# A change to a kernel

A Trainium2 kernel in raw Bass. Each change is traced through the code before it is run; then its result is given, and at the end why.

## The inputs

From the reference program:

~~~python
D_MODEL = 1024
BATCH = 1
SEQ = 256
DEPTH = 2
CHUNK = 64
Q_BLOCK = 128
SSD_HEADS = 16
SSD_HEAD_DIM = 64
SSD_INNER = SSD_HEADS * SSD_HEAD_DIM
SSD_GROUPS = 2
SSD_STATE = 128
SSD_CONV = 4
SSD_CONV_DIM = SSD_INNER + 2 * SSD_GROUPS * SSD_STATE
SB_HEADS = 8
SB_HEAD_DIM = 64
SB_WIDTH = SB_HEADS * SB_HEAD_DIM
MLA_HEADS = 8
MLA_Q_RANK = 256
MLA_KV_RANK = 128
MLA_NOPE = 64
MLA_ROPE = 32
MLA_V = 64
ROPE_THETA = 10000.0
FOX_HEADS = 8
FOX_HEAD_DIM = 64
FOX_WIDTH = FOX_HEADS * FOX_HEAD_DIM
EVEN_IN = SSD_INNER + SSD_CONV_DIM + SSD_HEADS + 3 * SB_WIDTH
EVEN_OUT = SSD_INNER + SB_WIDTH
ODD_IN = MLA_Q_RANK + MLA_KV_RANK + MLA_ROPE + 3 * FOX_WIDTH + FOX_HEADS
ODD_OUT = MLA_HEADS * MLA_V + FOX_WIDTH
MOE_GROUPS = 4
MOE_EXPERTS_PER_GROUP = 4
MOE_EXPERTS = MOE_GROUPS * MOE_EXPERTS_PER_GROUP
MOE_TOP_K = 2
MOE_FF = 256
DEEPNORM_ALPHA = (2.0 * DEPTH) ** 0.25
DEEPNORM_BETA = (8.0 * DEPTH) ** -0.25
LN_EPS = 1e-5
RMS_EPS = 1e-6
N_EVEN = (DEPTH + 1) // 2
def setup_inputs(seed=0):
    out = dict(first_inputs(seed))
    for name, value in second_inputs(seed + 1).items():
        if name != "x":
            out[name + "_2"] = value
    return out
def setup_inputs(seed=0):
    import zlib
    import numpy as np
    out = dict(_drawn_inputs(seed))
    spreads = {}
    factors = {'ev_d_skip': 6.202,
     'ev_norm_g': 2.96,
     'od_q_norm_g': 8.0,
     'od_kv_norm_g': 8.0,
     'moe_b_group': 8.0,
     'moe_b_expert': 4.306,
     'l1_da_q_norm_2': 3.183,
     'l1_da_k_norm_2': 3.714,
     'l1_da_lambda_q1_2': 2.964,
     'l1_da_lambda_q2_2': 3.185,
     'l1_da_subln_2': 3.279,
     'l1_moe_norm_2': 3.969}
    for name, (base, spread) in spreads.items():
        noise = np.random.default_rng([zlib.crc32(name.encode()), seed]).standard_normal(out[name].shape)
        drawn = base * np.exp(spread * noise) if base else spread * noise
        out[name] = __import__('jax').numpy.asarray(drawn.astype(out[name].dtype))
    for name, factor in factors.items():
        out[name] = (out[name] * factor).astype(out[name].dtype)
    return out
~~~

## The kernel

This version passes the check below. Parts that the changes do not touch are left out, as marked.

~~~python
import math
import numpy as np
import concourse.bass as bass
from concourse import mybir
F32 = mybir.dt.float32
F32R = mybir.dt.float32r
I32 = mybir.dt.int32
ALU = mybir.AluOpType
ACT = mybir.ActivationFunctionType
AX = mybir.AxisListType.X
P = 128
D = 1024
S = 256
T = S // P
DC = D // P
SSD_H, SSD_P, SSD_G, SSD_N = 16, 64, 2, 128
# ... lines 17 to 21 left out
HD = 64
SB_W = SB_H * HD
# ... lines 24 to 32 left out
DA_H = 8
ROT = 16
BLK = 256
# ... lines 36 to 42 left out
PW = 4096
PSLOTS = 2
# ... lines 45 to 50 left out
def piece_plan():
# ... lines 52 to 79 left out
    da = [(("q", "k", "v")[i // 2], "tok", columns("l1_da_w_qkv_2", 512 * i, 512 * (i + 1)), 512) for i in (0, 2, 4, 1, 3, 5)]
    da_out = [rows("l1_da_w_out_2", k) for k in range(2)]
# ... lines 82 to 108 left out
def parameter_array(inputs):
# ... lines 110 to 114 left out
    parts = {
# ... lines 116 to 123 left out
        "subln": np.tile(np.tile(inputs["l1_da_subln_2"], 4).reshape(P, 4), (1, 2)), "tables": shape_tables().reshape(T, P, 40).transpose(1, 0, 2),
# ... lines 125 to 130 left out
        parts[name] = inputs[name]
    return np.concatenate([np.ascontiguousarray(parts[name]).reshape(P, -1) for name, _ in PARAMETERS], axis=1)
def build(nc, w, out):
    sems = {}
    def sem(name):
        if name not in sems:
            sems[name] = nc.alloc_semaphore(name)
        return sems[name]
# ... lines 139 to 148 left out
    pieces_at = nc.sbuf_base - 4 * PSLOTS * PW
# ... lines 150 to 158 left out
    ARENA = 22312
    SMALL = 896
    arena = sb("arena", [P, ARENA])
    arena_at = nc.sbuf_base - 4 * ARENA
    small = sb("small", [P, SMALL])
    psum = [nc.alloc_psum_tensor(f"bank{i}", [P, 512], F32).ap() for i in range(8)]
    par, par_at = {}, 0
# ... lines 166 to 169 left out
        par[name] = ap if len(shape) == 1 else ap.rearrange("p (a b) -> p a b", a=shape[0])
# ... lines 171 to 178 left out
    even_out, odd_out, sg_out, da_out = (outs[t] for t in ("ev", "od", "sg", "da"))
# ... lines 180 to 186 left out
    def piece_ap(n):
        shape = piece_list[n][4]
        return piece_flat(n) if len(shape) == 1 else piece_flat(n).rearrange("p (a b) -> p a b", a=shape[0])
    FIRST_P, FIRST_O, PHASE, MIXER = {}, {}, {}, {}
# ... lines 191 to 204 left out
    TILES = [slice(j * P, (j + 1) * P) for j in range(T)]
# ... lines 206 to 217 left out
            released[n] = ("out_piece", FIRST_O[t] - MIXER[t] + k + 1) if k + 1 < len(outs) else ("out_tile", T * (MIXER[t] + 1))
# ... lines 219 to 221 left out
    def piece_wait(eng, n):
        eng.wait_ge(sem(f"piece_landed{n % PSLOTS}"), 32 * (n // PSLOTS + n % PSLOTS))
# ... lines 224 to 230 left out
    V = nc.vector
    arena_used = []
    def minus_abs(dst, x):
        return V.scalar_tensor_tensor(out=dst, in0=x, scalar=-1.0, in1=x, op0=ALU.mult, op1=ALU.min)
# ... lines 235 to 249 left out
    def parts_at(name, at, *shape):
        return nc.alloc_sbuf_tensor_at(name, [P] + list(shape), F32R, offset=at).ap()
# ... lines 252 to 254 left out
        at = small_at[0]
# ... lines 256 to 263 left out
    def over(ap, axis, n):
        a = ap.unsqueeze(axis)
        shape = list(a.shape)
        shape[axis] = n
        return a.to_broadcast(shape)
# ... lines 269 to 286 left out
        vlink(V.bn_aggr(out=moments[:, j, :], in_=stats[:, j]))
# ... lines 288 to 295 left out
        vlink(V.scalar_tensor_tensor(out=h[:, j, :], in0=h[:, j, :], scalar=moments[:, j, 0:1], in1=norm_vec[:, 0:D],
                                     op0=ALU.subtract, op1=ALU.mult))
    def layer_norm_end(j):
        root_wait_vector()
        vlink(V.scalar_tensor_tensor(out=h[:, j, :], in0=h[:, j, :], scalar=rstd[:, j:j + 1], in1=norm_vec[:, D:2 * D],
                                     op0=ALU.mult, op1=ALU.add), sem("h_ready"))
    def rms_begin(j):
        tile_moments(j)
        vlink(V.scalar_tensor_tensor(out=sq[:, j:j + 1], in0=moments[:, j, 0:1], scalar=moments[:, j, 0:1],
                                     in1=moments[:, j, 1:2], op0=ALU.mult, op1=ALU.add))
# ... lines 306 to 336 left out
    def x_lo_tile_vector(t, j):
        for b in range(2):
            V.wait_ge(sem("x_hi_ready"), 4 * MIXER[t] + 2 * j + b + 1)
            cs = slice(4 * b, 4 * b + 4)
            V.tensor_tensor(xm_lo[:, cs, TILES[j]], turned(t, j, b) if t == "od" else xT[:, cs, TILES[j]],
                            xm_hi[:, cs, TILES[j]].bitcast(F32), ALU.subtract).then_inc(sem("x_split"), 1)
    def x_hi_tiles_scalar(act, t):
        for j in range(T):
            for b in range(2):
                cs = slice(4 * b, 4 * b + 4)
# ... lines 347 to 352 left out
    def three_products(bank, a, b, start, stop):
        (a_hi, a_lo), (b_hi, b_lo) = a, b
        nc.tensor.matmul(bank, a_lo, b_hi, start=start, stop=False)
        nc.tensor.matmul(bank, a_hi, b_lo, start=False, stop=False)
        return nc.tensor.matmul(bank, a_hi, b_hi, start=False, stop=stop)
    pj_hi, pj_lo = parts_at("pj_hi", ffw_gu_at, DC, 512), parts_at("pj_lo", ffw_gu_at + 4 * DC * 512, DC, 512)
    xm_hi, xm_lo = parts_at("xm_hi", ffw_d_at, DC, S), parts_at("xm_lo", ffw_d_at + 4 * DC * S, DC, S)
    PLANS = {"ev": even_pieces, "od": odd_pieces, "sg": sg_pieces, "da": da_pieces}
    def x_lo_vector(t, b):
        V.wait_ge(sem("x_hi_ready"), DC // 2 * MIXER[t] + b + 1)
        cs = slice(2 * b, 2 * b + 2)
        V.tensor_tensor(xm_lo[:, cs, :], xT[:, cs, :], xm_hi[:, cs, :].bitcast(F32), ALU.subtract)\
            .then_inc(sem("x_split"), 1)
    def piece_hi_scalar(act, t, n, ks=range(4)):
        if n == len(PLANS[t]):
            return
        _, _, g, cols = PLANS[t][n]
        piece_wait(act, g)
        for k in ks:
# ... lines 372 to 375 left out
            nc.scalar.copy(pj_hi[:, 2 * k:2 * k + 2, 0:cols], piece_ap(g)[:, 2 * k:2 * k + 2, :]).then_inc(sem("pj_hi_ready"), 1)
    def piece_lo_vector(dve, t, n, ks):
        if n == len(PLANS[t]):
            return
        _, _, g, cols = PLANS[t][n]
        for k in ks:
            dve.wait_ge(sem("pj_hi_ready"), 4 * (FIRST_P[t] + n) + k + 1)
            cs = slice(2 * k, 2 * k + 2)
            V.tensor_tensor(pj_lo[:, cs, 0:cols], piece_ap(g)[:, cs, :], pj_hi[:, cs, 0:cols].bitcast(F32),
                            ALU.subtract).then_inc(sem("pj_split"), 1)
    def project_first_tensor(pe, t, first_bank):
        _, _, _, cols = PLANS[t][0]
# ... lines 388 to 415 left out
    def project_quarter(pe, t, n, k, first_bank):
        _, kind, g, cols = PLANS[t][n]
# ... lines 418 to 436 left out
    def out_tensor(pe, t, mix, mixT, plan):
        pe.wait_ge(sem("mix_ready"), MIXER[t] + 1)
        g = 0
        for k in range(len(plan)):
            for c in range(4):
                for j in range(T):
                    b = 4 + g // 4 % 2
                    if g % 4 == 0 and g >= 8:
                        pe.wait_ge(sem("mixt_read"), 2 * FIRST_O[t] + g // 4 - 1)
# ... lines 446 to 449 left out
                    if g % 4 == 0:
                        last.then_inc(sem("mixt_turned"), 1)
        for k, n in enumerate(plan):
            piece_wait(pe, n)
            pe.wait_ge(sem("mixt_read"), 2 * FIRST_O[t] + 2 * k + 2)
# ... lines 455 to 463 left out
            if k < len(plan) - 1:
                last.then_inc(sem("out_piece"), 1)
    def out_add_vector(t, j, scale, *done):
        V.wait_ge(sem("out_tile"), T * MIXER[t] + j + 1)
        for half in range(2):
# ... lines 469 to 471 left out
    def mixed_features_vector(t, mixT, n_pieces, gain=None):
        for g in range(2 * n_pieces):
            V.wait_ge(sem("mixt_turned"), 2 * FIRST_O[t] + g + 1)
# ... lines 475 to 481 left out
            ins.then_inc(sem("mixt_read"), 1)
# ... lines 483 to 563 left out
    def phases_gpsimd(pool):
# ... lines 565 to 570 left out
        both = (sq, rstd)
# ... lines 572 to 575 left out
        for phase, a, b in plan:
            if phase:
                pool.wait_ge(sem("phase_done"), phase)
            if a is not None:
                pool.dma_start(norm_vec[:, 0:D], bcast(a)).then_inc(sem("norm_landed"), 16)
            if b is not None:
                pool.dma_start(norm_vec[:, D:2 * D], bcast(b)).then_inc(sem("norm_landed"), 16)
# ... lines 583 to 606 left out
    dt_raw, dt, dt_e, da = tiny(T, SSD_H), tiny(T, SSD_H), tiny(T, SSD_H), tiny(T, SSD_H)
# ... lines 608 to 655 left out
    def sb_slot_scalar(act, i):
# ... lines 657 to 665 left out
        if 2 <= i < SB_H + 2:
# ... lines 667 to 670 left out
            nc.scalar.copy(sb_wT[:, v % 2], psum[6][:, 0:3 * P].rearrange("p (b t) -> p b t", b=3)).then_inc(sem("sb_wt"), 1)
# ... lines 672 to 683 left out
        vlink(V.tensor_tensor_scan(out=late, data0=late, data1=one[:, 2 * P - 1::-1], initial=0.0, op0=ALU.mult, op1=ALU.add))
        vlink(V.tensor_tensor_scan(out=early, data0=early, data1=one[:, 2 * P - 1:P - 1:-1], initial=0.0, op0=ALU.mult,
                                   op1=ALU.add))
        vlink(V.tensor_tensor(w_[:, :, 0:P - 1], take[:, :, 0:P - 1], left[:, :, 1:P], ALU.mult))
        vlink(V.tensor_tensor(w_[:, 1, P - 1:P], take[:, 1, P - 1:P], left[:, 2, 0:1], ALU.mult), sem("sb_weighted"))
    def ssd_tensor(pe, g, r):
# ... lines 690 to 704 left out
        if r == 0:
# ... lines 706 to 716 left out
            if g == 0:
                pe.wait_ge(sem("mixt_read"), 2)
# ... lines 719 to 741 left out
    def even_turn_tensor(pe, k):
        for c0 in (0, 2):
            g = 2 * k + c0 // 2
            bank = psum[(6 if k == 0 else 4) + c0 // 2]
            if k == 2:
                pe.wait_ge(sem("mixt_read"), g - 1)
# ... lines 748 to 753 left out
            last.then_inc(sem("mixt_turned"), 1)
# ... lines 755 to 760 left out
    def even_tensor(pe):
# ... lines 762 to 793 left out
        piece_wait(pe, even_out[0])
        for i, (j, half) in enumerate(((1, 0), (1, 1), (0, 0), (0, 1))):
# ... lines 796 to 799 left out
        last.then_inc(sem("out_piece"), 1)
        pe.wait_ge(sem("mix_ready"), 1)
        for k in (1, 2):
            even_turn_tensor(pe, k)
        for k in (1, 2):
            piece_wait(pe, even_out[k])
            pe.wait_ge(sem("mixt_read"), 2 * k + 2)
# ... lines 807 to 811 left out
            if k == 1:
                last.then_inc(sem("out_piece"), 1)
    def even_evacuate_scalar(act, n):
        A, name = nc.scalar, even_pieces[n][0]
        for half in range(2):
            full_wait(act, "ev", half, n)
            bank = psum[2 * (n % 2) + half]
            pair, cs = bank.rearrange("p (c t) -> p c t", c=2), slice(2 * half, 2 * half + 2)
# ... lines 820 to 835 left out
    def conv_tap_scalar(act, m):
# ... lines 837 to 841 left out
        nc.scalar.mul(xc[:, c, :], xp[:, n % 2, m % 4, 0:S], par["conv_w"][:, 0, c:c + 1]).then_inc(sem("ev_tap"), 1)
# ... lines 843 to 853 left out
    def ssd_scalar(act, g, r):
# ... lines 855 to 865 left out
        if r == 1:
            act.wait_ge(sem("ev_state_sum"), g + 1)
            nc.scalar.copy(state[:, g * 512:(g + 1) * 512], psum[6]).then_inc(sem("ev_state"), 1)
# ... lines 869 to 871 left out
    def even_scalar(act):
        A = nc.scalar
        for k in range(4):
            cs = slice(2 * k, 2 * k + 2)
            if k % 2 == 0:
                act.wait_ge(sem(f"x_landed{k // 2}"), 16)
            A.copy(xm_hi[:, cs, :], xT[:, cs, :]).then_inc(sem("x_hi_ready"), 1)
            act.wait_ge(sem(f"first_landed{k}"), 16)
            A.copy(pj_hi[:, cs, :], piece_ap(0)[:, cs, :]).then_inc(sem("pj_hi_ready"), 1)
        for n in range(EV_N):
            for k in range(4):
# ... lines 883 to 902 left out
                if at == 25:
                    act.wait_ge(sem("ev_bc"), 1)
                    A.copy(b_tok.rearrange("p j g n -> p (j g n)"), psum[5]).then_inc(sem("ev_btok"), 1)
                if at == 26:
                    for b in range(2):
                        act.wait_ge(sem("mixt_turned"), b + 1)
                        A.copy(ev_mixT[:, 0, 2 * b:2 * b + 2, :], psum[6 + b].rearrange("p (c t) -> p c t", c=2))\
                            .then_inc(sem("mixt_read"), 1)
# ... lines 911 to 924 left out
        act.wait_ge(sem("mix_ready"), 1)
# ... lines 926 to 935 left out
    def ssd_vector(dve, g, r):
        base, heads = 4 * g, slice(8 * g, 8 * g + 8)
        cols, mixed = slice(512 * g, 512 * g + 512), slice(SB_W + 512 * g, SB_W + 512 * g + 512)
        def weigh(s):
            j, _ = ssd_tile(g, s)
            dve.wait_ge(sem("ev_decay"), base + s + 1)
            vlink(V.tensor_tensor(decay[:, s], decay[:, s], over(cbm[:, j, g, :], 1, 4), ALU.mult), sem("ev_weights"))
# ... lines 943 to 946 left out
        if r == 0:
            for j in range(T):
# ... lines 949 to 951 left out
                if j == 0:
                    dve.wait_ge(sem("ev_dt_terms"), 4)
                    vlink(V.tensor_tensor(by_head(xdd[:, cols]), by_head(xdt[:, 0, cols]),
                                          over(carry[:, 1, 0, heads], 2, SSD_P), ALU.mult), sem("ev_xdd"))
# ... lines 956 to 981 left out
    def even_vector(dve):
# ... lines 983 to 989 left out
        for n in range(EV_N):
            for k in range(4):
# ... lines 992 to 1008 left out
                if at == 26:
                    dve.wait_ge(sem("ev_bc"), 2)
                    vlink(V.tensor_tensor(cbm.rearrange("p j g l -> p (j g) l"), psum[4].rearrange("p (i l) -> p i l", i=4),
                                          over(upto, 1, 4), ALU.mult), sem("ev_cbm"))
# ... lines 1013 to 1019 left out
        for at in (4 * EV_N, 4 * EV_N + 1):
# ... lines 1021 to 1026 left out
        for j in range(T):
# ... lines 1028 to 1031 left out
            vlink(V.tensor_scalar(ev_mix[:, j, SB_W:], ev_mix[:, j, SB_W:], rstd[:, j:j + 1], None, ALU.mult),
                  *([sem("mix_ready")] if j else []))
        for k in (1, 2):
            for b in range(2):
                V.wait_ge(sem("mixt_turned"), 2 * k + b + 1)
                V.tensor_tensor(ev_mixT[:, k, 2 * b:2 * b + 2, :], psum[4 + b].rearrange("p (c t) -> p c t", c=2),
                                over(par["ssd_norm"][:, k - 1, 2 * b:2 * b + 2], 2, S), ALU.mult).then_inc(sem("mixt_read"), 1)
# ... lines 1039 to 1042 left out
    def parts(name, *shape):
        at = carved[0]
# ... lines 1045 to 1048 left out
        at = carved[0]
# ... lines 1050 to 1117 left out
        last = make_step(t, u, loops, 1)
# ... lines 1119 to 1137 left out
            last = nc.tensor.transpose(psum[2][:, at:at + P], hid[:, st["par"], f * P:(f + 1) * P], ident)
        last.then_inc(sem("hid_turned"), 1)
    def down_tensor(pe, st, final=False, fs=(0, 1)):
        pe.wait_ge(sem("hidt_split"), st["s"] + 1)
        for f in fs:
            pe.wait_ge(sem(f"down_split{f}"), st["G"] + 1 + DOWN_CREDIT)
            for half in range(2):
                cols = slice(half * 512, (half + 1) * 512)
# ... lines 1146 to 1159 left out
    def gather_tensor(pe, q):
# ... lines 1161 to 1163 left out
        for half in range(2):
            cols = slice(half * 512, (half + 1) * 512)
# ... lines 1166 to 1189 left out
        for half in range(2):
# ... lines 1191 to 1224 left out
        last = middle(pe, "ff", 0, step, True)
# ... lines 1226 to 1283 left out
    def down_hi_scalar(act, blk, f):
# ... lines 1285 to 1287 left out
        nc.scalar.copy(dn_hi[:, f, :], ffw_d[:, blk["slot"], f, :]).then_inc(sem("down_hi_ready"), 1)
# ... lines 1289 to 1305 left out
                       psum[2][:, st["par"] * BLK:(st["par"] + 1) * BLK]).then_inc(sem("hidt_hi_ready"), 1)
    def row_x_scalar(act, q):
        for half in range(2):
            act.wait_ge(sem("gathered"), 2 * q + half + 1)
            nc.scalar.copy(row_x[:, half * 512:(half + 1) * 512], psum[5 + half]).then_inc(sem("row_x_ready"), 1)
# ... lines 1311 to 1315 left out
    def sums_hi_scalar(act, q, last):
        act.wait_ge(sem("scattered"), 4 * q + CREDIT)
        act.wait_ge(sem("down_piece"), DOWN_PIECES * (last["s"] + 1) + DOWN_USED)
        for half in range(2):
            nc.scalar.copy(yg_hi[:, half * 512:(half + 1) * 512], psum[3 + half]).then_inc(sem("yg_hi_ready"), 1)
    def pickr_scalar(act, q):
        act.wait_ge(sem("rowgate_ready"), q + 1)
        act.wait_ge(sem("scattered"), 4 * q + CREDIT)
        nc.scalar.copy(pick_r.rearrange("p j t -> p (j t)"), psum[7][:, 0:2 * P]).then_inc(sem("pickr_ready"), 1)
    def ff_scalar(act, t):
        q0 = FFS[t][2]
        if t == "ff":
            for j in range(T):
                act.wait_ge(sem("xt_tile"), T * FF_PHASE[t] + j + 1)
                nc.scalar.copy(xt_hi[:, :, TILES[j]], xT[:, :, TILES[j]]).then_inc(sem("xt_hi_ready"), 1)
            act.wait_ge(sem("rms_ready"), 3)
        else:
            for j in range(T):
# ... lines 1334 to 1336 left out
                nc.scalar.copy(tok_hi[:, j, :], (normed if t == "m2" else h)[:, j, :]).then_inc(sem("tok_hi_ready"), 1)
# ... lines 1338 to 1412 left out
    def ff_gpsimd(pool, t):
# ... lines 1414 to 1421 left out
        if t != "ff":
            for j in range(T):
                pool.wait_ge(sem("tok_hi_ready"), T * ROUTER[t] + j + 1)
                g.tensor_tensor(tok_lo[:, j, :], (normed if t == "m2" else h)[:, j, :], tok_hi[:, j, :].bitcast(F32),
                                ALU.subtract).then_inc(sem("tok_ready"), 1)
# ... lines 1427 to 1449 left out
            ins = V.scalar_tensor_tensor(out=hid[:, st["par"], :], in0=silu_buf[:, st["par"], :],
                                         scalar=rstd[:, st["tile"]:st["tile"] + 1], in1=up, op0=ALU.mult, op1=ALU.mult)
        else:
            ins = V.scalar_tensor_tensor(out=hid[:, st["par"], :], in0=silu_buf[:, st["par"], :],
                                         scalar=row_gate[:, st["col"]:st["col"] + 1], in1=up, op0=ALU.mult, op1=ALU.mult)
# ... lines 1455 to 1458 left out
             hidT_hi[:, st["par"]].rearrange("p f t -> p (f t)")).then_inc(sem("hidt_split"), 1)
    def pick_vector(dve, t, u, q):
        if isinstance(u, int) and u == 0:
            V.sem_inc(sem("gate_picked"), 1)
        else:
            cols = gates[:, :, bass.ds(4 * u, 4)] if t != "m2" else gates[:, :, bass.ds(u, 4)]
            V.tensor_tensor(unit_gate, cols, cols, ALU.max).then_inc(sem("gate_picked"), 1)
# ... lines 1466 to 1468 left out
        for half in range(2):
# ... lines 1470 to 1481 left out
    def sums_lo_vector(dve, q):
        for half in range(2):
            dve.wait_ge(sem("yg_hi_ready"), 2 * q + half + 1)
            cols = slice(half * 512, (half + 1) * 512)
# ... lines 1486 to 1570 left out
    def load_gate_up(sp, t, n, dst, landed):
        blk = w[f"gate_up_{t}"][bass.ds(n, 1)].rearrange("a p c n -> p (a c) n")
        for half in range(2):
            cs = slice(half * DC // 2, (half + 1) * DC // 2)
            sp.dma_start(dst[:, cs, :], blk[:, cs, :]).then_inc(landed[half], 16)
# ... lines 1576 to 1578 left out
    def load_piece_half(sp, n, half):
# ... lines 1580 to 1583 left out
        cols = slice(half * width // 2, (half + 1) * width // 2)
        sp.dma_start(piece_flat(n)[:, cols], piece_source(n)[:, cols]).then_inc(sem(f"piece_landed{n % PSLOTS}"), 16)
# ... lines 1586 to 1698 left out
    def overflow_vector(dve, t, flag):
        n_units, nb = FFS[t][3], FFS[t][4]
        done, pe = sem(f"ov_dve_{t}"), sem(f"ov_pe_{t}")
        with dve.If(flag > 0):
            with dve.Fori(0, n_units) as u:
# ... lines 1704 to 1709 left out
                cols = gates[:, :, bass.ds(4 * u, 4)] if nb == 4 else gates[:, :, bass.ds(u, 4)]
# ... lines 1711 to 1720 left out
                def block_of(b):
# ... lines 1722 to 1727 left out
                    for half in range(2):
                        cols = slice(half * 512, (half + 1) * 512)
# ... lines 1730 to 1747 left out
        vlink(V.tensor_reduce(out=value, in_=vals, axis=AX, op=ALU.max))
        vlink(V.tensor_tensor(r_eq[:, :, 0:n], vals, value.to_broadcast([P, T, n]), ALU.is_equal))
        vlink(V.tensor_tensor(r_sc[:, :, 0:n], r_eq[:, :, 0:n], over(rank[:, 0:n], 1, T), ALU.mult))
        vlink(V.tensor_reduce(out=r_m2, in_=r_sc[:, :, 0:n], axis=AX, op=ALU.max))
        vlink(V.tensor_tensor(onehot, r_sc[:, :, 0:n], r_m2.to_broadcast([P, T, n]), ALU.is_equal), *done)
    def route_vector(dve, t, bias):
        grouped = FFR[t]
        n = 4 if grouped else MOE2_E
        cols = 20 if grouped else MOE2_E
# ... lines 1757 to 1799 left out
        vlink(V.tensor_reduce(out=r_sc[:, 0, :], in_=counts, axis=AX, op=ALU.add))
        vlink(V.tensor_reduce(out=r_sum[:, 0], in_=r_sc[:, 0, :], axis=AX, op=ALU.max))
# ... lines 1802 to 1809 left out
        vlink(V.tensor_reduce(out=r_sum, in_=r_two[:, :, 0:n], axis=AX, op=ALU.add))
# ... lines 1811 to 1873 left out
    def odd_tensor(pe):
# ... lines 1875 to 1891 left out
        piece_wait(pe, odd_up)
        wq = piece_ap(odd_up)[:, 0:2 * MLA_H * MLA_K].rearrange("p (c n) -> p c n", c=2)
        wkv = piece_ap(odd_up)[:, 2 * MLA_H * MLA_K:]
        for j in range(T):
# ... lines 1896 to 1898 left out
            for half, (a, b) in enumerate(((0, 512), (512, MLA_H * MLA_K))):
# ... lines 1900 to 1920 left out
        for half in range(2):
# ... lines 1922 to 1931 left out
        def value(u, s):
            return v_mla[:, s, u, :] if u < MLA_H else fox_v[:, s, (u - MLA_H) * HD:(u - MLA_H + 1) * HD]
        attention_tensor(pe, "odd", MLA_H + FOX_H, logits, at_probs, at_probsT, value, HD)
        out_tensor(pe, t, odd_mix, odd_mixT, odd_out)
    def head_ones(first, odd):
        rows = slice(first, first + 32)
        return over(ident[rows, first + odd:first + FOX_H:2], 2, S)
    def odd_scalar(act):
# ... lines 1940 to 1943 left out
        A.copy(c_tok[:, 0, :], psum[OD_BANK[0]][:, 0:OD_CF]).then_inc(sem("bank0_read"), 1)
# ... lines 1945 to 1952 left out
        A.mul(foxq_even[0:64, 0:2, :], b0[0:64], HD ** -0.5)
        A.mul(foxq_odd[64:P, 0:2, :], b0[64:P], HD ** -0.5).then_inc(sem("bank0_read"), 1)
        A.copy(foxk_even[64:96], head_ones(64, 0))
        A.copy(foxk_odd[0:32], head_ones(0, 1))
        act.wait_ge(sem("od_turned"), 1)
        A.copy(foxk_even[96:P], over(fox_sums[96:P], 1, 4))
        A.copy(foxk_odd[32:64], over(fox_sums[32:64], 1, 4)).then_inc(sem("od_fsum_read"), 1)
# ... lines 1960 to 1962 left out
        A.copy(foxk_even[0:64, 0:2, :], b0[0:64])
        A.copy(foxk_odd[64:P, 0:2, :], b0[64:P]).then_inc(sem("bank0_read"), 1)
        for j in range(T):
            act.wait_ge(sem("od_up"), j + 1)
            qv = q_cat[:, j].rearrange("p h d -> p (h d)")
            A.copy(qv[:, 0:512], psum[(6, 2)[j]])
            A.copy(qv[:, 512:], psum[(7, 3)[j]][:, 0:MLA_H * MLA_K - 512]).then_inc(sem("od_qcat"), 1)
        full_wait(act, "od", 0, 3)
        A.copy(fox_v[:, 0, :], psum[OD_BANK[3]]).then_inc(sem("bank0_read"), 1)
        for n in (1, 3, 5, 7):
            act.wait_ge(sem("od_cat_turned"), n + 1)
            A.copy((mla_qT, mla_kT)[n // 4][0:MLA_K, 2 * (n % 4):2 * (n % 4) + 2, :],
                   psum[n % 6][0:MLA_K, :].rearrange("p (h t) -> p h t", h=2)).then_inc(sem("turned_read1"), 1)
        attention_scalar(act, "odd", MLA_H + FOX_H, at_masked, at_nbias, at_probs, at_sums, at_probsT)
        act.wait_ge(sem("mix_ready"), 2)
        first_weights_scalar(act, "m1")
    def rope(x1, x2, cos, sin, tmps):
# ... lines 1980 to 1984 left out
        vlink(V.tensor_tensor(x1, a, b, ALU.subtract))
        vlink(V.tensor_tensor(x2, c, d, ALU.add))
    def odd_vector(dve):
# ... lines 1988 to 2001 left out
        vlink(V.scalar_tensor_tensor(out=f_x, in0=c_tok[:, :, C_ALL + ROPE:], scalar=-1.0, in1=over(par["f_bias"], 1, T),
                                     op0=ALU.mult, op1=ALU.subtract))
        vlink(minus_abs(f_e, f_x), sem("od_f_negabs"))
        for i, (a, b) in enumerate(((0, Q_RANK), (Q_RANK, C_ALL))):
# ... lines 2006 to 2012 left out
        vlink(V.scalar_tensor_tensor(out=log_f, in0=f_x, scalar=0.0, in1=f_e, op0=ALU.max, op1=ALU.add))
        vlink(V.tensor_copy(log_wide.rearrange("p j (q c) -> p j q c", q=4)[:, :, :, 0:FOX_H], over(log_f, 2, 4)),
              sem("od_ready"))
        for j in range(T):
            for i, (a, b) in enumerate(((0, Q_RANK), (Q_RANK, C_ALL))):
# ... lines 2018 to 2020 left out
        for j in range(T):
            pe_k = c_tok[:, j:j + 1, C_ALL:C_ALL + ROPE]
            cos, sin = (over(tab[:, j, 16 * i:16 * i + 16], 1, 1) for i in range(2))
            rope(pe_k[:, :, 0:16], pe_k[:, :, 16:32], cos, sin, [x[:, 0:1, :] for x in (rope_a, rope_b, rope_c, rope_d)])
            vlink(V.tensor_copy(k_cat[:, j, :, NOPE:], over(c_tok[:, j, C_ALL:C_ALL + ROPE], 1, MLA_H)))
# ... lines 2026 to 2028 left out
        vlink(V.tensor_scalar(foxq_even[0:64, 2:4, :], b1[0:64], HD ** -0.5, None, ALU.mult))
        vlink(V.tensor_scalar(foxq_odd[64:P, 2:4, :], b1[64:P], HD ** -0.5, None, ALU.mult), sem("bank1_read"))
        piece_lo_vector(dve, "od", 2, (3,))
        dve.wait_ge(sem("od_turned"), 1)
        vlink(V.tensor_scalar(foxq_even[64:96], over(fox_sums[64:96], 1, 4), -1.0, None, ALU.mult))
        vlink(V.tensor_scalar(foxq_odd[0:32], over(fox_sums[0:32], 1, 4), -1.0, None, ALU.mult))
        dve.wait_ge(sem("od_turned"), 2)
        vlink(V.tensor_tensor(cT[:, 0:2, :], psum[6].rearrange("p (c t) -> p c t", c=2), over(par["q_norm"], 2, S), ALU.mult))
# ... lines 2037 to 2050 left out
        for j in range(T):
            cos, sin = (over(tab[:, j, 16 * i:16 * i + 16], 1, MLA_H) for i in range(2))
# ... lines 2053 to 2062 left out
        def write(u, bank, scale, done):
            vlink(V.tensor_tensor(odd_mix[:, :, u * HD:(u + 1) * HD],
                                  bank[:, 0:T * HD].rearrange("p (j d) -> p j d", j=T), over(scale, 2, HD), ALU.mult), done)
        attention_vector("odd", MLA_H + FOX_H, look, at_masked, at_nbias, at_sums, write)
        vlink(V.memset(at_nbias[:, 0, :], 0.0), sem("mix_ready"))
# ... lines 2068 to 2077 left out
    ca(4 * D)
    spatialT = [sg_turned[:, 3, :].rearrange("p (g t) -> p g t", g=SG_G), ca(SG_G, P)]
    sgt_hi, sgt_lo = parts_at("sgt_hi", arena_at + 4 * 12288, 4, 4, S), parts_at("sgt_lo", arena_at + 4 * 8192, T, SG_W)
    so_hi, so_lo = parts_at("so_hi", arena_at + 4 * 16384, 4, D), parts_at("so_lo", arena_at + 4 * 4096, 4, D)
    so_last = parts_at("so_last", pieces_at + 4 * PW * (sg_out[3] % PSLOTS), 4, D)
# ... lines 2083 to 2097 left out
    def sg_turn_tensor(pe, k):
        first = 2 * FIRST_O["sg"]
        pe.wait_ge(sem("gated"), 2 * k + 4)
        for b in range(2):
            if k:
                pe.wait_ge(sem("mixt_read"), first + 2 * k - 1 + b)
# ... lines 2104 to 2107 left out
            last.then_inc(sem("mixt_turned"), 1)
    def sg_tensor(pe):
# ... lines 2110 to 2124 left out
        for i in range(4):
            pe.wait_ge(sem("mixt_read"), 2 * FIRST_O[t] + 2 * i + 2)
            lo = so_lo if i < 3 else so_last
            for j in range(T):
# ... lines 2129 to 2131 left out
                for c in range(4):
                    if j == 0:
                        pe.wait_ge(sem("so_split"), 4 * i + c + 1)
                    for half in range(2):
                        cols = slice(half * 512, (half + 1) * 512)
                        at = 512 * i + S * (c % 2) + j * P
                        last = three_products(psum[2 * j + half], (sgt_hi[:, i, c, TILES[j]], sgt_lo[:, c // 2, at:at + P]),
                                              (so_hi[:, c, cols], lo[:, c, cols]), i == 0 and c == 0, i == 3 and c == 3)
                    if j and i < 3:
                        last.then_inc(sem("so_used"), 1)
# ... lines 2142 to 2147 left out
    def sg_out_hi_scalar(act, i, c):
        if c == 0:
            piece_wait(act, sg_out[i])
        if i:
            act.wait_ge(sem("so_used"), 4 * (i - 1) + c + 1)
        nc.scalar.copy(so_hi[:, c, :], piece_ap(sg_out[i])[:, c, :]).then_inc(sem("so_hi_ready"), 1)
    def sg_out_lo_vector(dve, i, c):
        dve.wait_ge(sem("so_hi_ready"), 4 * i + c + 1)
        V.tensor_tensor((so_lo if i < 3 else so_last)[:, c, :], piece_ap(sg_out[i])[:, c, :], so_hi[:, c, :].bitcast(F32),
                        ALU.subtract).then_inc(sem("so_split"), 1)
    def sg_turned_scalar(act, k):
# ... lines 2159 to 2165 stand in the diff
            for k in range(4):
                piece_hi_scalar(act, "sg", n + 1, (k,))
                if n == 7:
                    sg_out_hi_scalar(act, 0, k)
                if 4 * n + k in SG_TURN:
                    sg_turned_scalar(act, SG_TURN[4 * n + k])
            if n == 0:
                act.wait_ge(sem("rms_ready"), 2)
            dst, cols = (sg_v if n < 4 else sg_mix), slice((n % 4) * 512, (n % 4 + 1) * 512)
            for half in range(2):
                full_wait(act, "sg", half, n)
                nc.scalar.activation(dst[:, half, cols], psum[2 * (n % 2) + half], ACT.Gelu_apprx_tanh,
                                     scale=rstd[:, half:half + 1]).then_inc(sem(f"bank{half}_read"), 1)
            if n < 4:
                for half in range(2):
# ... lines 2181 to 2183 left out
                    nc.scalar.activation(sg_junk, sg_v[:, half, cols], ACT.Square, accum_out=sg_sums[:, half, n:n + 1])\
# ... lines 2185 to 2193 left out
    def sg_gate_vector(dve, i):
        cols = slice(512 * i, 512 * (i + 1))
        for j in range(T):
            dve.wait_ge(sem("sg_mixed"), 2 * i + j + 1)
            read_wait(dve, "sg", j, 5 + i)
            for m in range(2):
                g = 2 * i + m
                u = sg_mix[:, j, g * SG_C:(g + 1) * SG_C]
                vlink(V.scalar_tensor_tensor(out=u, in0=psum[4 + j][:, m * SG_C:(m + 1) * SG_C],
# ... lines 2203 to 2209 stand in the diff
                            ALU.subtract).then_inc(sem("mixt_read"), 1)
    def sg_vector(dve):
        for j in range(T):
            rms_begin(j)
            rms_end()
        for n in range(8):
            for k in range(4):
# ... lines 2217 to 2232 left out
                if at == 19:
                    root_wait_vector()
                    dve.wait_ge(sem("spatial_landed"), 16)
                    for j in range(T):
                        vlink(V.scalar_tensor_tensor(out=spatialT[j], in0=spatial, scalar=sg_rstd[:, j:j + 1],
                                                     in1=over(upto, 1, SG_G), op0=ALU.mult, op1=ALU.mult),
# ... lines 2239 to 2265 left out
    def x_lo_dense_vector(dve, j):
        dve.wait_ge(sem("xt_hi_ready"), j + 1)
        rest(xt_lo[:, :, TILES[j]], xT[:, :, TILES[j]], xt_hi[:, :, TILES[j]]).then_inc(sem("xt_split"), 1)
# ... lines 2269 to 2273 left out
    def dense_vector(dve):
        ff_vector(dve, "ff")
        dve.sem_inc(sem("phase_done"), 1)
        for j in range(T):
            features_tile_vector("da", j, par["l1_mix_norm_2"], sem("xt_chunks"))
            x_lo_tile_vector("da", j)
# ... lines 2280 to 2283 left out
    def normed_tile_vector(j):
        root_wait_vector()
        vlink(V.scalar_tensor_tensor(out=normed[:, j, :], in0=h[:, j, :], scalar=rstd[:, j:j + 1], in1=norm_vec[:, 0:D],
                                     op0=ALU.mult, op1=ALU.mult), sem("normed"))
    def moe_second_vector(dve):
        dve.wait_ge(sem("norm_landed"), 176)
        gain = par["l1_moe_norm_2"]
        out_add_vector("da", 0, 1.0, sem("h_ready"))
        rms_begin(0)
        normed_tile_vector(0)
        out_add_vector("da", 1, 1.0, sem("h_ready"))
# ... lines 2295 to 2303 left out
    MAPS = 2 * DA_H
    da_qk = ca(T, 2 * MAPS, HD)
    da_v = ca(T, D)
    da_q_even, da_q_odd, da_kT = ca(DA_H, S), ca(DA_H, S), ca(DA_H, S)
    da_mix = ca(T, D)
    da_mixT = ca(2, 4, S)
    da_masked, da_probs, da_probsT = ca(2, 3, P), ca(2, 3, P), ca(2, 3, P)
    da_first = ca(T, P)
    da_sq = ca(T, 512)
    rope_both, rope_cross = ca(T, 8, ROT), ca(T, 8, ROT)
# ... lines 2314 to 2319 stand in the diff
    lam_tmp, lam_sum = spare[:, P:2 * P].rearrange("p (a d) -> p a d", a=2), tiny(2)
    neg_lam = tiny(1)
    DA_U0, DA_SQUARED, DA_TURNED = FIRST_U["dat"], 10, 4
    DA_ROUND = {0: 0, 1: 1, 3: 2, 4: 3}
    DA_MAPS = (0, 2, 1, 3)
# ... lines 2325 to 2331 stand in the diff
            pe.wait_ge(sem("at_masked"), DA_U0 + 8)
        n = DA_MAPS[o]
        for g in range(2):
            pe.wait_ge(sem(f"turned_read{g}"), DA_TURNED + o)
            for i in range(4):
                c, j = 4 * n + 2 * g + i // 2, i % 2
# ... lines 2338 to 2340 left out
    def da_step_tensor(pe, first, i):
# ... lines 2342 to 2358 left out
        if i >= 2:
            u = first + i - 2
            pe.wait_ge(sem("at_probst"), DA_U0 + u + 1)
            if u == 0:
                read_wait(pe, "da", 0, 3)
                read_wait(pe, "da", 1, 3)
            if u:
                pe.wait_ge(sem("at_written"), DA_U0 + u)
            head = slice((u // 2) * P, (u // 2 + 1) * P)
            for b, (j, s) in enumerate(TRI):
# ... lines 2369 to 2371 left out
            last.then_inc(sem("at_outputs"), 1)
    def da_mix_turn_tensor(pe, k):
        pe.wait_ge(sem("mix_ready"), 4 + k)
        for b in range(2):
            for i in range(4):
                c, j = 2 * b + i // 2, i % 2
# ... lines 2378 to 2389 stand in the diff
        for n in range(1, 6):
            if n >= 2:
                read_wait(pe, t, 0, n - 1)
                read_wait(pe, t, 1, n - 1)
            for k in range(4):
                project_quarter(pe, t, n, k, 2 * (n % 2))
# ... lines 2396 to 2398 left out
                if at in DA_TURN:
                    da_turn_tensor(pe, DA_TURN[at])
        read_wait(pe, t, 0, 5)
        read_wait(pe, t, 1, 5)
        da_mix_turn_tensor(pe, 0)
        parts = 0
# ... lines 2405 to 2425 stand in the diff
        src = psum[(6, 4)[o // 2] + g].rearrange("p (c t) -> p c t", c=2)
        cs = slice(4 * (n % 2) + 2 * g, 4 * (n % 2) + 2 * g + 2)
        gain = par["da_columns"][:, n // 2:n // 2 + 1]
        if n < 2:
            return [(da_q_even[0:64, cs, :], src[0:64], gain[0:64]), (da_q_odd[64:P, cs, :], src[64:P], gain[64:P])]
        return [(da_kT[:, cs, :], src, gain)]
    def da_step_scalar(act, first, i):
        if i < 8:
# ... lines 2434 to 2437 left out
            for j, (a, b) in enumerate(((0, 1), (1, 3))):
# ... lines 2439 to 2441 left out
        if 1 <= i <= 8:
# ... lines 2443 to 2446 left out
            nc.scalar.copy(da_probsT[:, u % 2, :, :], psum[6][:, 0:3 * P].rearrange("p (i t) -> p i t", i=3))\
                .then_inc(sem("at_probst"), 1)
    def da_evacuate_scalar(act, n):
        A, name = nc.scalar, da_pieces[n][0]
        b0, b1 = psum[2 * (n % 2)], psum[2 * (n % 2) + 1]
        full_wait(act, "da", 0, n)
        if n == 0:
            act.wait_ge(sem("rms_ready"), 6)
        if name == "v":
            A.mul(da_v[:, 0, 512 * (n // 3):512 * (n // 3 + 1)], b0, rstd[:, 0:1]).then_inc(sem("bank0_read"), 1)
# ... lines 2457 to 2459 left out
        full_wait(act, "da", 1, n)
        A.activation(da_sq[:, 1, :], b1, ACT.Square, scale=rstd[:, 1:2]).then_inc(sem("squared"), 1)
        if name == "q":
            for j, bank in enumerate((b0, b1)):
                A.mul(da_qk[:, j, 8 * (n // 3):8 * (n // 3) + 8, :].rearrange("p m d -> p (m d)"), bank, rstd[:, j:j + 1])\
                    .then_inc(sem(f"bank{j}_read"), 1)
    def da_turned_scalar(act, o):
        act.wait_ge(sem("da_qk_turned"), 2 * o + 1)
        for dst, src, gain in da_turned_parts(DA_MAPS[o], 0):
            last = nc.scalar.mul(dst, src, gain)
        last.then_inc(sem("turned_read0"), 1)
    def da_scalar(act):
        x_hi_tiles_scalar(act, "da")
        for n in range(6):
            for k in range(4):
                at = 4 * n + k
                piece_hi_scalar(act, "da", n + 1, (k,))
                if k == 3:
                    da_evacuate_scalar(act, n)
                if at in DA_STEP:
# ... lines 2480 to 2488 stand in the diff
        ms = da_ms[DA_MAPS[o]]
        dve.wait_ge(sem("squared"), DA_SQUARED + o + 1)
        vlink(V.tensor_reduce(out=ms, in_=da_sq.rearrange("p j (m d) -> p (j m) d", d=HD), axis=AX, op=ALU.add),
              sem("da_summed"))
        vlink(V.tensor_scalar(ms, ms, 1.0 / HD, RMS_EPS, ALU.mult, ALU.add))
        root_ask_vector()
        da_asked[n] = roots["asked"]
    def da_heads_end_vector(dve, n):
        m = DA_MAPS[DA_ROUND[n]]
        dve.wait_ge(sem("root_found"), da_asked[n])
        maps = slice(8 * m, 8 * m + 8)
        if m < 2:
            read_wait(dve, "da", 0, n + 1)
            read_wait(dve, "da", 1, n + 1)
            vlink(V.tensor_scalar(da_ms[m], da_ms[m], -HD ** -0.5, None, ALU.mult))
        else:
            for j in range(T):
                vlink(V.scalar_tensor_tensor(out=da_qk[:, j, maps, :],
                                             in0=psum[2 * (n % 2) + j].rearrange("p (m d) -> p m d", d=HD),
                                             scalar=rstd[:, j:j + 1], in1=over(da_ms[m][:, 8 * j:8 * j + 8], 2, HD),
                                             op0=ALU.mult, op1=ALU.mult), sem(f"bank{j}_read"))
        x = da_qk[:, :, maps, 0:ROT]
        cos, sin = over(da_cos[:, m // 2], 2, 8), over(da_sin[:, m // 2], 2, 8)
# ... lines 2512 to 2522 left out
    def da_setup_begin_vector(dve):
# ... lines 2524 to 2529 left out
        vlink(V.tensor_tensor(ang, par["tables"][:, :, 32:40], over(posf, 2, 8), ALU.mult))
# ... lines 2531 to 2543 left out
    def da_setup_end_vector(dve):
# ... lines 2545 to 2547 left out
        for i, name in enumerate(("da_q_norm", "da_k_norm")):
            first, second = over(par[name][:, 0:8], 1, T), over(par[name][:, 8:ROT], 1, T)
# ... lines 2550 to 2555 left out
        vlink(V.tensor_tensor(neg_lam, lam_sum[:, 1:2], lam_sum[:, 0:1], ALU.subtract))
        vlink(V.tensor_scalar(neg_lam, neg_lam, -LAMBDA_INIT, None, ALU.add))
    def da_mask_vector(dve, u):
# ... lines 2559 to 2562 left out
        for j, (a, b) in enumerate(((0, 1), (1, 3))):
# ... lines 2564 to 2567 left out
    def da_write_vector(dve, u):
        dve.wait_ge(sem("at_outputs"), DA_U0 + u + 1)
        vlink(V.reciprocal(at_sums[:, u, :], at_sums[:, u, :]))
        scale = over(at_sums[:, u, :], 2, P)
# ... lines 2572 to 2576 left out
        head = slice(n * P, (n + 1) * P)
        vlink(V.tensor_tensor(da_mix[:, :, head], src, scale, ALU.mult), sem("at_written"))
        vlink(V.scalar_tensor_tensor(out=da_mix[:, :, head], in0=da_mix[:, :, head], scalar=neg_lam, in1=da_first,
                                     op0=ALU.mult, op1=ALU.add))
# ... lines 2581 to 2587 left out
    def da_norm_end_vector(k):
        root_wait_vector()
        for j in range(T):
            y = da_mix[:, j, 512 * k:512 * (k + 1)].rearrange("p (h d) -> p h d", d=P)
            vlink(V.scalar_tensor_tensor(out=y, in0=y, scalar=1.0 - LAMBDA_INIT, in1=over(da_hs[:, k, j, :], 2, P),
                                         op0=ALU.mult, op1=ALU.mult), *([sem("mix_ready")] if j else []))
    def da_turned_vector(dve, o):
        dve.wait_ge(sem("da_qk_turned"), 2 * o + 2)
        for dst, src, gain in da_turned_parts(DA_MAPS[o], 1):
            last = V.tensor_scalar(dst, src, gain, None, ALU.mult)
        last.then_inc(sem("turned_read1"), 1)
    def da_values_vector(dve, n):
        full_wait(dve, "da", 1, n)
# ... lines 2601 to 2610 stand in the diff
        vlink(V.memset(at_sums, 0.0))
        for n in range(6):
            for k in range(4):
                at = 4 * n + k
                i = DA_STEP.get(at, -1)
                if at == 12:
# ... lines 2617 to 2621 left out
                piece_lo_vector(dve, "da", n + 1, (k,))
# ... lines 2623 to 2628 left out
                if at == 22:
                    da_norm_end_vector(0)
                if at in DA_TURN:
                    da_turned_vector(dve, DA_TURN[at])
        da_values_vector(dve, 5)
        da_mixed_vector(dve, 0)
# ... lines 2635 to 2645 stand in the diff
        @block.sync
        def _(sp):
            for b in range(2):
                sp.dma_start(xT[:, 4 * b:4 * b + 4, :], w["x_features"][:, 4 * b:4 * b + 4, :])\
                    .then_inc(sem(f"x_landed{b}"), 16)
            for k in range(4):
                cols = slice(k * PW // 4, (k + 1) * PW // 4)
                sp.dma_start(piece_flat(0)[:, cols], piece_source(0)[:, cols]).then_inc(sem(f"first_landed{k}"), 16)
# ... lines 2654 to 2717 left out
def gate_up_blocks(gate, up):
    e, d, n = gate.shape
    parts = [m.reshape(e, P, DC, n // BLK, BLK).transpose(0, 3, 1, 2, 4) for m in (gate, up)]
    return np.concatenate(parts, axis=4).reshape(e * n // BLK, P, DC, 2 * BLK)
# ... lines 2722 to 2724 left out
def feed_forward_arrays(inputs):
    weights = {t: [inputs[f"moe_w_{m}"][i] for m in ("gate", "up", "down")] for i, t in enumerate(("m0", "m1"))}
# ... lines 2727 to 2740 left out
def kernel(**inputs):
# ... lines 2742 to 2754 left out
    out = nc.dram_tensor("out", (1, S, D), _mybir.dt.float32, kind="ExternalOutput").ap()
# ... lines 2756 to 2758 left out
~~~

## The check

Each version is built for the chip and then run in the instruction-level simulator with its race detector on. The run must end, and the outputs must be finite and agree with the reference within bounds. A version can fail by a data race, a semaphore race, a deadlock, NaN or inf, wrong values, a read of memory that it has not written, or a refusal by the build. The simulator fills memory that was never written with NaN and refuses most reads of bytes that still belong to an earlier tile.

## Change 1, to the kernel above

~~~diff
--- before.py
+++ after.py
@@ -2159,7 +2159,7 @@
         for b in range(2):
             act.wait_ge(sem("mixt_turned"), 2 * (FIRST_O["sg"] + k) + b + 1)
             nc.scalar.copy(sgt_hi[:, k, 2 * b:2 * b + 2, :], psum[6 + b].rearrange("p (c t) -> p c t", c=2))\
-                .then_inc(sem("sg_turned_hi"), 1)
+                .then_inc(sem("turned_hi"), 1)
     def sg_scalar(act):
         x_hi_tiles_scalar(act, "sg")
         for n in range(8):
@@ -2203,7 +2203,7 @@
                                              scalar=par["b_spatial"][:, g:g + 1], in1=u, op0=ALU.add, op1=ALU.mult),
                       *([sem("gated")] if m else []), *([sem("mix_ready")] if m and i == 3 and j else []))
     def sg_turned_vector(dve, k):
-        dve.wait_ge(sem("sg_turned_hi"), 2 * k + 2)
+        dve.wait_ge(sem("turned_hi"), 2 * k + 2)
         for b in range(2):
             V.tensor_tensor(sgt_lo[:, b, 512 * k:512 * (k + 1)].rearrange("p (c t) -> p c t", c=2),
                             psum[6 + b].rearrange("p (c t) -> p c t", c=2), sgt_hi[:, k, 2 * b:2 * b + 2, :].bitcast(F32),
@@ -2314,6 +2314,12 @@
     da_ms = [ca(T * 8) for _ in range(4)]
     da_hs = ca(2, T, DA_H // 2)
     da_hs_flat = [da_hs[:, k].rearrange("p j h -> p (j h)") for k in range(2)]
+    DA_MIX_AT = arena_at + 4 * (T * 2 * MAPS * HD + T * D + 3 * DA_H * S)
+    dat_lo = parts_at("dat_lo", DA_MIX_AT, T, D)
+    dat_hi = parts_at("dat_hi", DA_MIX_AT + 4 * T * D, 2, 4, S)
+    do_hi = [parts_at("do_hi0", arena_at, 4, D), parts_at("do_hi1", arena_at + 4 * (T * 2 * MAPS * HD + T * D + DA_H * S), 4, D)]
+    do_lo = [parts_at(f"do_lo{k}", pieces_at + 4 * PW * (n % PSLOTS), 4, D) for k, n in enumerate(da_out)]
+    DO_DONE, DT_DONE = 16, 8
     da_cos, da_sin = (spare[:, 64 * i:64 * (i + 1)].rearrange("p (a j r) -> p a j r", a=2, j=T) for i in range(2))
     ang, turns, half_sin, cs_cos, cs_sin = (tiny(T, 8) for _ in range(5))
     posf = tiny(T)
@@ -2325,7 +2331,7 @@
     da_asked = {}
     DA_TURN = {6: 0, 11: 1, 20: 2, 23: 3}
     DA_STEP = {12 + i: i for i in range(10)}
-    DA_OUT_BEHIND = (0, 1, 2, 3, 4, 8, 9, 9)
+    DA_OUT_BEHIND = (1, 2, 3, 4, 5, 8, 9, 9)
     def da_turn_tensor(pe, o):
         pe.wait_ge(sem("da_rotated"), o + 1)
         if o == 2:
@@ -2378,12 +2384,27 @@
                 last = nc.tensor.transpose(psum[4 * k + b][:, i * P:(i + 1) * P],
                                            da_mix[:, j, 512 * k:512 * (k + 1)].rearrange("t (p c) -> t c p", c=4)[:, c, :], ident)
             last.then_inc(sem("mixt_turned"), 1)
-    def da_out_tensor(k, j, half, cs):
-        for c in cs:
-            last = nc.tensor.matmul(psum[2 * j + half], da_mixT[:, k, c, TILES[j]],
-                                    piece_ap(da_out[k])[:, c, half * 512:(half + 1) * 512],
-                                    start=(k == 0 and c == 0), stop=(k == 1 and c == 3))
+    def da_out_tensor(pe, k, j, c):
+        pe.wait_ge(sem("so_split"), DO_DONE + 4 * k + c + 1)
+        at = 512 * k + S * (c % 2) + j * P
+        for half in range(2):
+            cols = slice(half * 512, (half + 1) * 512)
+            last = three_products(psum[2 * j + half], (dat_hi[:, k, c, TILES[j]], dat_lo[:, c // 2, at:at + P]),
+                                  (do_hi[k][:, c, cols], do_lo[k][:, c, cols]), k == 0 and c == 0, k == 1 and c == 3)
         return last
+    def da_out_hi_scalar(act, k, c):
+        if c == 0:
+            piece_wait(act, da_out[k])
+        nc.scalar.copy(do_hi[k][:, c, :], piece_ap(da_out[k])[:, c, :]).then_inc(sem("so_hi_ready"), 1)
+    def da_out_lo_vector(dve, k, c):
+        dve.wait_ge(sem("so_hi_ready"), DO_DONE + 4 * k + c + 1)
+        V.tensor_tensor(do_lo[k][:, c, :], piece_ap(da_out[k])[:, c, :], do_hi[k][:, c, :].bitcast(F32), ALU.subtract)\
+            .then_inc(sem("so_split"), 1)
+    def da_mixed_scalar(act, k):
+        for c in range(4):
+            act.wait_ge(sem("mixt_turned"), 2 * (FIRST_O["da"] + k) + c // 2 + 1)
+            nc.scalar.mul(dat_hi[:, k, c, :], psum[4 * k + c // 2][:, S * (c % 2):S * (c % 2 + 1)], par["subln"][:, k, c:c + 1])\
+                .then_inc(sem("turned_hi"), 1)
     def da_tensor(pe):
         t = "da"
         project_first_tensor(pe, t, 0)
@@ -2405,21 +2426,19 @@
         for i in range(10):
             da_step_tensor(pe, 8, i)
             for _ in range(DA_OUT_BEHIND.count(i)):
-                j, half, cs = 1 - parts // 4, parts // 2 % 2, ((0, 1), (2, 3))[parts % 2]
+                c, j = parts // 2, 1 - parts % 2
                 if parts == 0:
-                    piece_wait(pe, da_out[0])
                     pe.wait_ge(sem("mixt_read"), 2 * FIRST_O[t] + 2)
                     read_wait(pe, t, 0, 6)
                     read_wait(pe, t, 1, 6)
-                last = da_out_tensor(0, j, half, cs)
+                last = da_out_tensor(pe, 0, j, c)
                 parts += 1
-        last.then_inc(sem("out_piece"), 1)
+        last.then_inc(sem("so_used"), 1)
         da_mix_turn_tensor(pe, 1)
-        piece_wait(pe, da_out[1])
         pe.wait_ge(sem("mixt_read"), 2 * FIRST_O[t] + 4)
         for j in range(T):
-            for half in range(2):
-                last = da_out_tensor(1, j, half, range(4))
+            for c in range(4):
+                last = da_out_tensor(pe, 1, j, c)
             last.then_inc(sem("out_tile"), 1)
     def da_turned_parts(n, g):
         o = DA_MAPS.index(n)
@@ -2480,9 +2499,15 @@
                     da_step_scalar(act, 0, DA_STEP[at])
                 if at in DA_TURN:
                     da_turned_scalar(act, DA_TURN[at])
+        da_mixed_scalar(act, 0)
         for i in range(9):
             da_step_scalar(act, 8, i)
-        act.wait_ge(sem("mix_ready"), 5)
+            if i < 4:
+                da_out_hi_scalar(act, 0, i)
+        for c in range(4):
+            da_out_hi_scalar(act, 1, c)
+        da_mixed_scalar(act, 1)
+        act.wait_ge(sem("so_used"), 13)
         first_weights_scalar(act, "m2")
     def da_heads_begin_vector(dve, n):
         o = DA_ROUND[n]
@@ -2601,10 +2626,15 @@
         vlink(V.tensor_scalar(da_v[:, 1, 512 * (n // 3):512 * (n // 3 + 1)], psum[2 * (n % 2) + 1], rstd[:, 1:2], None,
                               ALU.mult), sem("bank1_read"))
     def da_mixed_vector(dve, k):
-        for b in range(2):
-            dve.wait_ge(sem("mixt_turned"), 2 * (FIRST_O["da"] + k) + b + 1)
-            V.tensor_tensor(da_mixT[:, k, 2 * b:2 * b + 2, :], psum[4 * k + b].rearrange("p (c t) -> p c t", c=2),
-                            over(par["subln"][:, k, 2 * b:2 * b + 2], 2, S), ALU.mult).then_inc(sem("mixt_read"), 1)
+        dve.wait_ge(sem("mixt_turned"), 2 * (FIRST_O["da"] + k) + 2)
+        for c in range(4):
+            dve.wait_ge(sem("turned_hi"), DT_DONE + 4 * k + 2 * (c // 2) + 2)
+            at = 512 * k + S * (c % 2)
+            last = V.scalar_tensor_tensor(out=dat_lo[:, c // 2, at:at + S], in0=psum[4 * k + c // 2][:, S * (c % 2):S * (c % 2 + 1)],
+                                          scalar=par["subln"][:, k, c:c + 1], in1=dat_hi[:, k, c, :].bitcast(F32),
+                                          op0=ALU.mult, op1=ALU.subtract)
+            if c % 2:
+                last.then_inc(sem("mixt_read"), 1)
     def da_vector(dve):
         vlink(V.memset(da_q_even[64:P], 0.0))
         vlink(V.memset(da_q_odd[0:64], 0.0))
@@ -2635,11 +2665,17 @@
         for i in range(10):
             if i < 8:
                 da_mask_vector(dve, 8 + i)
+            if i < 4:
+                da_out_lo_vector(dve, 0, i)
             if i >= 2:
                 da_write_vector(dve, 6 + i)
         da_norm_begin_vector(1)
+        da_out_lo_vector(dve, 1, 0)
         da_norm_end_vector(1)
+        da_out_lo_vector(dve, 1, 1)
         da_mixed_vector(dve, 1)
+        da_out_lo_vector(dve, 1, 2)
+        da_out_lo_vector(dve, 1, 3)
         first_weights_vector(dve, "m2")
     block = nc.Block()
     with block as block:
~~~

### Trace

1. Hunks in order.
   - `sg_turned_hi` becomes `turned_hi`, at one increment and one wait.
   - New F32R views: `dat_lo`, `dat_hi`, `do_hi[0..1]`, `do_lo[0..1]`, with constants 16 and 8.
   - `DA_OUT_BEHIND` changes from (0,1,2,3,4,8,9,9) to (1,2,3,4,5,8,9,9).
   - `da_out_tensor` becomes three products behind `so_split`. New ACT and DVE helpers split the out weights and the turned mix.
   - `da_tensor` drops both `piece_wait`s and replaces the `out_piece` increment with `so_used`.
   - `da_scalar` gains splits and ends on `so_used` 13 instead of `mix_ready` 5.
   - `da_mixed_vector` writes `dat_lo`. `da_vector` interleaves the lo splits.

2. Semaphore bases.
   - `turned_hi`: `sg_turned_scalar` adds one per b, over 4 values of k, giving 8 = `DT_DONE`.
   - `so_hi_ready` and `so_split`: sg adds 4 pieces x 4 c, giving 16 = `DO_DONE`.
   - `so_used`: sg increments under `if j and i < 3` once per c, giving 12, so the one da increment makes 13. The largest sg wait is 4*2+3+1 = 12, which da cannot meet early, because PE issues its increment after all sg matmuls.

3. Addresses, in floats from `arena_at`, taking the da carve to begin there (the reset line is left out).
   - `da_qk` 0..4096, `da_v` 4096..6144, `da_q_even` 6144..8192, `da_q_odd` 8192..10240, `da_kT` 10240..12288, `da_mix` 12288..14336, `da_mixT` 14336..16384.
   - `DA_MIX_AT` is 4096+2048+6144 = 12288. So `dat_lo` lies on `da_mix` and `dat_hi` on `da_mixT`.
   - `do_hi0` lies on `da_qk`. `do_hi1` starts at 4096+2048+2048 = 8192, over `da_q_odd` and `da_kT`.
   - `do_lo[k]` lies on its own piece slot, 4096 floats, equal to `PW`.

4. Does `do_hi0` overwrite `da_qk` while PE still transposes it? `da_turned_scalar(3)` waits only for `da_qk_turned` 7, and the g=1 transposes come after that. But `da_mixed_scalar(0)` precedes the copies and waits `mixt_turned`, which PE raises in `da_mix_turn_tensor(0)`, behind every `da_turn_tensor`. The Trainium skill's TensorE page says matmuls start and complete in program order, so those reads have ended.

5. Does `do_hi1` overwrite q and k too early? ACT writes it after its nine steps. At i=8 it copies `psum[6]` into `da_probsT` for u=15. Those transposes sit in PE's step 8, behind the logits of u=15 in step 7. All reads of `da_q_odd` and `da_kT` are earlier on PE. The step's wait lines are left out, but the copied transposes have to come from that step. `da_v` is not touched.

6. `dat_lo` over a live `da_mix`. For k=0, c=0..3 the offsets in a row are 0 and 256, rows 0 and 1, so only columns 0..511 are written. `da_write_vector` for u=8..15 gives heads 4..7, columns 512..1023. PE's k=0 transposes read 0..511, and DVE first waits `mixt_turned` base+2, so they are done. For k=1 the columns are 512..1023 behind base+4. The PE slice `at = 512*k + S*(c%2) + j*P` matches the write and the transposed layout (position i is c%2 times 256 plus j times 128).

7. PSUM collisions between ACT and DVE on the turned banks. The PSUM page says two engines reading one bank and quadrant collide, so the reads must be kept apart.
   - k=0: ACT reads bank 0 for c=0,1 (`turned_hi` 9, 10), then bank 1 (11, 12).
   - DVE at c=0 waits 8+0+0+2 = 10, so both ACT reads of bank 0 have ended. At c=2 it waits 12.
   - k=1: the waits are 14 and 16 on banks 4 and 5.
   - ACT waits per bank, base+1 then base+2, so it does not read a bank that PE is filling.

8. Out banks. Parts 0 and 1 are (c=0,j=1) at i=1 and (c=0,j=0) at i=2, so banks 0 and 1 are now written earlier than before. Part 0 waits `mixt_read` base+2. DVE raises it at c=1 and c=3, its last reads of banks 0 and 1, after ACT's. Banks 2 and 3 are covered by `read_wait(pe, t, 0, 6)` and its twin. The first round of steps overlaps projections on banks 0..3, so steps use 4..7. Each 2j+half bank holds one group: start at k=0,c=0, stop at k=1,c=3.

9. Is there a wait cycle in the second round?
   - PE at i=1 needs `so_split` 17: DVE lo(0,0), behind ACT hi(0,0), behind the exponent of u=8, behind mask 8, behind PE's i=0.
   - i=3 needs 18: DVE trip 1, behind ACT trip 1, whose copy needs PE's step 1.
   - i=5 and i=8 need 19: DVE trip 2. i=9 needs 20: DVE trip 3, behind `da_write_vector` of u=8, which needs PE's step 2.
   - Every dependency points to an earlier PE step.

10. The tail. DVE lo(1,0) needs ACT hi(1,0), which follows ACT's i=8 and needs only the piece. `da_norm_end_vector(1)` then brings `mix_ready` to 5, PE turns k=1, ACT and DVE split it, `mixt_read` reaches base+4, and DVE adds lo(1,2) and lo(1,3) for `so_split` 24. No cycle. The dropped wait on `mix_ready` 5 is still implied: `da_mixed_scalar(1)` waits on transposes that PE issues only after it.

11. Weight splitting in place. `da_out_lo_vector` has output and in0 at identical addresses, element by element, after ACT's copy of that c (`so_hi_ready`). The DMA landing reaches DVE through ACT's `piece_wait` at c==0, and PE through `so_split`. No raw piece is read later.

12. Legality and values. `dat_hi` is ACT's rounded psum times a [P,1] gain; DVE forms the same product minus the hi part, with one PSUM input. Outputs are F32R in SBUF. `subln` is tiled to a (2,4) shape, so `[:, k, c:c+1]` exists. `last` covers earlier DVE writes, since the next Vector op starts only when the pipe is empty.

13. Does a release depend on the missing `out_piece`? `released[n]` names it for the first out piece, but `da_out` are two pieces of the last mixer with `PSLOTS = 2`. A later load would have to reuse the slot; the load list is left out, and none shows.

14. What may overwrite the new buffers during the k=1 matmuls? `first_weights_scalar` now waits `so_used` 13, which frees `do_hi0` and, by PE order, `da_v`. But `do_hi1`, `dat_lo` and `dat_hi` stay live until the last `out_tile`, while `first_weights_vector` and the j=0 work of `moe_second_vector` (`normed`) may run. The addresses of those buffers are left out. The split start of `do_hi1`, leaving 4096..8192 free, agrees with 8192 floats of hi and lo weights at the arena's start, but no printed line closes this.

15. Weighing: counts, banks, overlays and order all close on printed lines. The riskiest accesses are `do_hi0` over `da_qk`, closed by the `mixt_turned` wait in `da_mixed_scalar(0)`, and the late life of `do_hi1`, open only in unseen lines, where a data race would be the likeliest failure. The forecast is a pass.

Verdict before the run: it passes the check (chance of passing: 78 in 100).

### Result

The version passed the check. It also gave the right result on a Trainium2 chip.

## Why change 1 passed

A near version failed with a data race:

~~~text
PsumBankConflict: PSUM bank conflict (core 0): DVE READ(bank0) and the earlier Activation READ(bank0) both use PSUM bank 0, partitions 0-31, and nothing orders them: the earlier instruction is Activation instruction #846 and engine DVE is only synchronized with Activation instructions through #845.
Prior Instruction I-9233 : ACT Activation wait:S[mixt_turned]>=19 out=[dt.float32r@dat_hi_75_set+256:[[2048, 128], [1, 256]]] in=[dt.float32@bank0_set+256:[[512, 128], [1, 256]], 0, dt.float32@par_all_set+882:[[971, 128], [1, 1]], 0] func=ActivationFunctionType.Identity  update:S[turned_hi]++1
[cut]
~~~

From that version to this one:

~~~diff
--- before.py
+++ after.py
@@ -2629,5 +2629,5 @@
         dve.wait_ge(sem("mixt_turned"), 2 * (FIRST_O["da"] + k) + 2)
         for c in range(4):
-            dve.wait_ge(sem("turned_hi"), DT_DONE + 4 * k + c + 1)
+            dve.wait_ge(sem("turned_hi"), DT_DONE + 4 * k + 2 * (c // 2) + 2)
             at = 512 * k + S * (c % 2)
             last = V.scalar_tensor_tensor(out=dat_lo[:, c // 2, at:at + S], in0=psum[4 * k + c // 2][:, S * (c % 2):S * (c % 2 + 1)],
~~~

It holds because the two readers of each turned bank are ordered by bank, not by column. `da_mixed_scalar` reads one bank twice, for an even and an odd c, and adds one to `turned_hi` each time. `da_mixed_vector` reads the same bank behind `DT_DONE + 4 * k + 2 * (c // 2) + 2`. sg leaves 8, so for k=0 the waits are 10, 10, 12, 12, and for k=1 14, 14, 16, 16. Each is met only when both Activation reads of that bank have ended.

The near version waited `DT_DONE + 4 * k + c + 1`, which is 9 at c=0. That covers only the first half of `bank0`. The message's prior instruction I-9233 reads `bank0_set+256`, the c=1 half, and is Activation instruction #846. DVE was synchronized only through #845. Its columns differ from those DVE reads at c=0, yet the bank and partitions 0-31 are shared.

The deciding rule is in the message and on the Trainium skill's PSUM page: ScalarE and VectorE reads of one bank and quadrant collide even at disjoint columns. The value at c=0 would have been ready at 9, so a data dependency alone did not suffice. Banks 1, 4 and 5 would likely have met the same fault in the near version (not run).

The trace in hindsight. The forecast was right. Step 7 decided it: it computed the waits 10, 12, 14 and 16 and tied them to bank collisions, which is the near version's fault. One false step, 12: "the next Vector op starts only when the pipe is empty". The Vector page says that a next op which is not held starts earlier, so an empty pipe is not what lets the c=1 and c=3 increments cover the earlier writes. The counts 13, 17 to 20 and 24 and the address 8192 recount correctly. Step 5 rested partly on left-out wait lines, step 13 on an unseen load list, and step 14 on unseen addresses. The pass settles steps 13 and 14 for the simulator, and the chip's result was right too.

To carry over. When a split makes ScalarE and VectorE both read a PSUM bank in several column slices, check that the second engine's wait counts every read of that bank and quadrant by the first that nothing else orders, not only the slice whose value it needs.
